# A change to a kernel

A Trainium2 kernel in Tile. Each change is traced through the code before it is run; then its result is given, and at the end why.

## The inputs

From the reference program:

~~~python
D_MODEL = 1024
BATCH = 1
SEQ = 1024
DEPTH = 2
N_META = 16
N_A_LAYERS = DEPTH // 2
N_B_LAYERS = DEPTH - N_A_LAYERS
POOL_WINDOWS = (2, 4, 8, 16)
N_POOL_GROUPS = len(POOL_WINDOWS)
POOL_GROUP_DIM = D_MODEL // N_POOL_GROUPS
HEAD_DIM = 64
N_Q_HEADS = D_MODEL // HEAD_DIM
N_KV_HEADS = max(1, N_Q_HEADS // 8)
GROUP = N_Q_HEADS // N_KV_HEADS
ATTN_DIM = N_Q_HEADS * HEAD_DIM
KV_DIM = N_KV_HEADS * HEAD_DIM
WINDOW = 128
BLOCK = 128
N_BUCKETS = 32
MAX_DISTANCE = 128
D_FF = (((8 * D_MODEL + 2) // 3 + 255) // 256) * 256
EPS = 1e-6
PAD_FRONT = (-N_META) % BLOCK
kernel_name = "yoco_pool_swa_sink_hybrid"
_drawn_inputs = setup_inputs
def setup_inputs(seed: int = 0) -> dict:
    key = jax.random.key(seed)
    ks = jax.random.split(key, 24)
    f32 = jnp.float32
    def nrm(k, shape, scale):
        return jax.random.normal(k, shape, f32) * scale
    def gain(k, shape):
        return jnp.ones(shape, f32) + 0.05 * jax.random.normal(k, shape, f32)
    return {
        "x": nrm(ks[0], (BATCH, SEQ, D_MODEL), 1.0),
        "meta_tokens": nrm(ks[1], (N_META, D_MODEL), 1.0),
        "norm_mix_pre": gain(ks[2], (DEPTH, D_MODEL)),
        "norm_mix_post": gain(ks[3], (DEPTH, D_MODEL)),
        "norm_ffn_pre": gain(ks[4], (DEPTH, D_MODEL)),
        "norm_ffn_post": gain(ks[5], (DEPTH, D_MODEL)),
        "pool_w": nrm(ks[6], (N_A_LAYERS, N_POOL_GROUPS, POOL_GROUP_DIM, POOL_GROUP_DIM), POOL_GROUP_DIM ** -0.5),
        "pool_scale": gain(ks[7], (N_A_LAYERS, D_MODEL)) + 0.05 * jax.random.normal(ks[8], (N_A_LAYERS, D_MODEL), f32),
        "kv_norm": gain(ks[9], (D_MODEL,)),
        "w_k": nrm(ks[10], (D_MODEL, KV_DIM), D_MODEL ** -0.5),
        "b_k": nrm(ks[11], (KV_DIM,), 0.02),
        "w_v": nrm(ks[12], (D_MODEL, KV_DIM), D_MODEL ** -0.5),
        "b_v": nrm(ks[13], (KV_DIM,), 0.02),
        "w_q": nrm(ks[14], (N_B_LAYERS, D_MODEL, ATTN_DIM), D_MODEL ** -0.5),
        "b_q": nrm(ks[15], (N_B_LAYERS, ATTN_DIM), 0.02),
        "w_o": nrm(ks[16], (N_B_LAYERS, ATTN_DIM, D_MODEL), ATTN_DIM ** -0.5),
        "b_o": nrm(ks[17], (N_B_LAYERS, D_MODEL), 0.02),
        "sinks": nrm(ks[18], (N_B_LAYERS, N_Q_HEADS), 0.5),
        "rel_bias": nrm(ks[19], (N_BUCKETS, N_Q_HEADS), 0.3),
        "w_gate_up": nrm(ks[20], (DEPTH, D_MODEL, 2 * D_FF), D_MODEL ** -0.5),
        "w_down": nrm(ks[21], (DEPTH, D_FF, D_MODEL), D_FF ** -0.5),
    }
def setup_inputs(seed=0):
    import zlib
    import numpy as np
    out = dict(_drawn_inputs(seed))
    spreads = {}
    factors = {'b_k': 44.238, 'b_q': 5.253, 'sinks': 8.0}
    for name, (base, spread) in spreads.items():
        noise = np.random.default_rng([zlib.crc32(name.encode()), seed]).standard_normal(out[name].shape)
        drawn = base * np.exp(spread * noise) if base else spread * noise
        out[name] = __import__('jax').numpy.asarray(drawn.astype(out[name].dtype))
    for name, factor in factors.items():
        out[name] = (out[name] * factor).astype(out[name].dtype)
    return out
~~~

## The kernel

This version passes the check below. Parts that the changes do not touch are left out, as marked.

~~~python
import math
from contextlib import ExitStack
import concourse.bass as bass
import concourse.tile as tile
from concourse import mybir
from concourse.masks import make_identity
from concourse._compat import with_exitstack
F32 = mybir.dt.float32
F32R = mybir.dt.float32r
AF = mybir.ActivationFunctionType
ALU = mybir.AluOpType
P = 128
D = 1024
NK = D // P
L = 1040
NMETA = 16
DFF = 2816
NF = DFF // P
NH = 16
EPS = 1e-6
NEG = -1.0e30
WINDOWS = (2, 4, 8, 16)
CA = ((0, 528, 264), (528, 512, 512))
CB = ((16, 512, 512), (528, 512, 512))
C3 = float(3.0 * 2.0 ** (-2.0 / 3.0))
LNA = float(math.log(2.0) / -3.0)
(V_PRE0, V_POST0, V_FPRE0, V_FPOST0, V_KV, V_PRE1, V_POST1, V_FPRE1, V_FPOST1,
 V_SCALE, V_BO, V_BQ) = (8 * i for i in range(12))
# ... lines 29 to 50 stand in the diff
            xs[st, c] = dram.tile([P, NK, CA[c][1]], F32, name=f"xs{st}{c}")
    vec = const.tile([P, NV], F32, name="vec")
    nc.sync.dma_start(vec, vecs)
    nvec = const.tile([P, NV], F32, name="nvec")
    nc.vector.tensor_scalar(nvec, vec, -1.0, None, op0=ALU.mult)
    ones = const.tile([P, P], F32, name="ones")
    nc.vector.memset(ones, 1.0 / D)
    ident = const.tile([P, P], F32, name="ident")
    make_identity(nc, ident)
    epsb = const.tile([P, 1], F32, name="epsb")
# ... lines 61 to 73 stand in the diff
        return ap if n == s else ap.rearrange("p (a b) -> p a b", b=s)
    def psv(ps, n, s):
        return ps[:, :n] if n == s else ps.rearrange("p (a b) -> p a b", b=512)[:, :, :s]
    def mm3(ps, wh, wl, xh, xl, n, s, first, last):
        subs = [(512 * i, s * i) for i in range(n // s)]
        for a, b, st, sp in ((wh, xh, first, False), (wh, xl, False, False), (wl, xh, False, last)):
            for po, xo in subs:
                nc.tensor.matmul(ps[:, po:po + s], a, b[:, xo:xo + s], start=st, stop=sp)
# ... lines 82 to 114 stand in the diff
            nc.scalar.activation(acc, src, AF.Square)
        else:
# ... lines 117 to 127 stand in the diff
            op = ALU.subtract
        else:
            nc.vector.tensor_tensor(sub2(R, s), mv, sub2(pre_nr, s), op=ALU.mult)
            mi = nc.vector.tensor_tensor(R, R, pre_nr, op=ALU.mult)
# ... lines 132 to 137 stand in the diff
        for m in range(NK):
            xl = xlp.tile([P, n], F32, tag="xl", name=name("xl"))
            nc.sync.dma_start(xl, xsrc[:, m])
            nc.vector.scalar_tensor_tensor(out=y[:, m], in0=y[:, m], scalar=vec[:, gpost + m:gpost + m + 1], in1=R,
                                           op0=ALU.mult, op1=ALU.mult)
            nc.vector.tensor_tensor(xl, xl, y[:, m], op=op)
            nc.sync.dma_start(xdst[:, m], xl)
            if hi is not None:
# ... lines 146 to 176 stand in the diff
            a = actp.tile([P, 2, 2, n], F32R, tag="act", name=name("act"))
            acts[p, c] = a
# ... lines 179 to 185 stand in the diff
                            n, s, k == 0, k == NK - 1)
                    ps.append(psv(pt, n, s))
                    if k2 == 0:
# ... lines 189 to 204 stand in the diff
                        n, s, j == 0, j == 1)
                yv = sub2(y[:, m], s)
                if p == 0:
# ... lines 208 to 258 stand in the diff
            nc.scalar.activation(sc[:rows, 2:3], sc[:rows, 2:3], AF.Exp, bias=lnab[:rows], scale=-0.5)
            nc.vector.tensor_tensor(sc[:rows, 1:2], sc[:rows, 1:2], sc[:rows, 2:3], op=ALU.mult)
            nc.vector.tensor_tensor(sc[:rows, 1:2], sc[:rows, 1:2], sc[:rows, 2:3], op=ALU.mult)
            nc.vector.scalar_tensor_tensor(out=sc[:rows, 3:4], in0=sc[:rows, 1:2], scalar=-C3, in1=sc[:rows, 2:3],
                                           op0=ALU.add, op1=ALU.mult)
            nc.scalar.activation(xr[:rows, 0], raw[:rows], AF.Copy, scale=sc[:rows, 3:4])
# ... lines 265 to 295 stand in the diff
                            off = w0 - (NMETA + P * i) + NLEAD
                            e = E[:, g, off:off + wn]
                            terms += [(xb[i][:, 0, cs], e), (xb[i][:, 1, cs], e)]
                        else:
# ... lines 300 to 319 stand in the diff
                for kc in range(2):
                    o = ((g % 2) * 2 + kc) * 256 + nb * P
                    w = wps[g // 2]
                    mm3(ps, w[:, 0, o:o + P], w[:, 1, o:o + P], ph[:, 2 * g + kc], plo[:, 2 * g + kc], n, s,
# ... lines 324 to 363 stand in the diff
                ps = bank("mm")
                for k in range(NK):
                    mm3(ps, wk[:, 0, k * P:(k + 1) * P], wk[:, 1, k * P:(k + 1) * P], hi[:, k, sl], lo[:, k, sl],
                        s, s, k == 0, k == NK - 1)
                t = tmp.tile([P, s], F32, tag="tmp", name=name("kt"))
                nc.vector.tensor_tensor(t, ps[:, :s], nra[c][:, sl], op=ALU.mult)
                nc.vector.tensor_scalar(t, t, nvec[:, V_BK:V_BK + 1], 0.125, op0=ALU.add, op1=ALU.mult)
                for kv in range(2):
                    src = t[64 * kv:64 * kv + 64]
                    own = KK[64 * kv:64 * kv + 64, kv, 0, gsl]
                    nc.scalar.copy(own, src)
                    nc.scalar.copy(KK[64 - 64 * kv:128 - 64 * kv, kv, 0, gsl], src)
# ... lines 376 to 381 stand in the diff
                        s, s, k == 0, k == NK - 1)
                if i == 0:
# ... lines 384 to 389 stand in the diff
                ps = bank("t")
                nc.tensor.transpose(ps[:rows, :P], vT[:, a - t0:a - t0 + rows], ident)
                pv = ps[:rows, :P].rearrange("p (k d) -> p k d", k=2)
                hv = V[:rows, :, 0, 64 + P * j:P + P * j]
                nc.scalar.copy(hv, pv)
# ... lines 395 to 401 stand in the diff
            sl = slice(o, o + 512)
            if j == 0:
                qs[c, hg] = wp.tile([P, 4, 512], F32R, tag="w8", name=name("qs"))
            q = qs[c, hg]
            ps = bank("mm")
            for k in range(NK):
                mm3(ps, w[:, 0, k * P:(k + 1) * P], w[:, 1, k * P:(k + 1) * P], hi[:, k, sl], lo[:, k, sl],
                    512, 512, k == 0, k == NK - 1)
            t = tmp.tile([P, 512], F32, tag="tmp", name=name("qt"))
            nc.vector.tensor_tensor(t, ps, nra[c][:, sl], op=ALU.mult)
            m = 2 * hg + j
            for e in range(2):
                hs, ls = slice(64 * e, 64 * e + 64), slice(64 - 64 * e, 128 - 64 * e)
                nb = nvec[hs, V_BQ + m:V_BQ + m + 1]
                nc.scalar.activation(q[hs, 2 * j + e], t[hs], AF.Identity, bias=nb)
                nc.vector.scalar_tensor_tensor(out=q[ls, 2 * j + e], in0=t[hs], scalar=nb,
                                               in1=q[hs, 2 * j + e].bitcast(F32), op0=ALU.add, op1=ALU.subtract)
        def attend(c, hg, b):
            kv = hg // 2
            q = qs[c, hg]
            g = 4 * c + b
            q0 = NMETA + P * g
            w0, nw = (0, 144) if g == 0 else (q0 - P, 256)
# ... lines 425 to 427 left out
            mx, nm, su, es, ri = (sm[:, i] for i in range(5))
            sk = vec[:, V_SINK + 4 * hg:V_SINK + 4 * hg + 4]
            for j in range(2):
                ps = bank("s")
                for e in range(2):
                    hd = 2 * j + e
                    for hl in range(2):
                        nc.tensor.matmul(ps[:, 256 * e:256 * e + nw], q[:, hd, P * b:P * b + P],
                                         KK[:, kv, hl, w0:w0 + nw], start=hl == 0, stop=hl == 1)
                for e in range(2):
                    hd = 2 * j + e
                    nc.vector.tensor_tensor_reduce(out=p[:, hd, :nw], in0=ps[:, 256 * e:256 * e + nw],
                                                   in1=bt[:, hd, 256 - nw:], scale=1.0,
                                                   scalar=NEG, op0=ALU.add, op1=ALU.max,
                                                   accum_out=mx[:, hd:hd + 1])
            nc.vector.tensor_tensor(mx, mx, sk, op=ALU.max)
            nc.vector.tensor_scalar(nm, mx, -1.0, None, op0=ALU.mult)
            nc.vector.tensor_tensor(es, sk, nm, op=ALU.add)
            for hd in range(4):
                nc.scalar.activation(p[:, hd, :nw], p[:, hd, :nw], AF.Exp, bias=nm[:, hd:hd + 1],
                                     accum_out=su[:, hd:hd + 1])
            nc.scalar.activation(es, es, AF.Exp)
            nc.vector.tensor_tensor(su, su, es, op=ALU.add)
            nc.vector.reciprocal(ri, su)
# ... lines 452 to 468 stand in the diff
                    es_ = slice(256 * e, 256 * e + 256)
                    for vh, ph_ in ((0, 0), (0, 1), (1, 0)):
                        nc.tensor.matmul(po[:, :256], V[:r, kv, vh, vo:vo + P], pT[:r, ph_, k, es_],
                                         start=i == 0, stop=i == 11)
                        i += 1
            if b == 0:
                os_[c, hg] = wp.tile([P, 2, 2, 512], F32R, tag="w8", name=name("oT"))
            o = os_[c, hg]
            pv = po[:, :256].rearrange("p (j t) -> p j t", j=2)
            hv = o[:, 0, :, P * b:P * b + P]
# ... lines 479 to 488 stand in the diff
                for j in range(2):
                    mm3(ps, w[j][:, 0, m * P:(m + 1) * P], w[j][:, 1, m * P:(m + 1) * P], o[:, 0, j], o[:, 1, j],
                        512, 512, j == 0, j == 1)
                if hg == 0:
# ... lines 493 to 557 stand in the diff
    v = math.log(d / 16.0) / math.log(8.0) * 16.0
    return min(31, 16 + int(v))
def _shape_constants():
    import numpy as np
    band = np.zeros((P, 4, EW), np.float32)
    mband = np.zeros((NMETA, 4, 2, 272), np.float32)
    for gi, w in enumerate(WINDOWS):
        for t in range(P):
            for dt in range(w):
                band[t, gi, NLEAD + t + dt] = -1.0 / w
            band[t, gi, NLEAD + t] += 1.0
        full = np.zeros((NMETA, 272), np.float64)
        for t in range(NMETA):
# ... lines 571 to 574 left out
        hi = np.ldexp(np.round(m * 2048.0) / 2048.0, e)
        mband[:, gi, 0] = hi.astype(np.float32)
        mband[:, gi, 1] = (full - hi).astype(np.float32)
    return band, mband
def kernel(**inputs):
# ... lines 580 to 582 left out
    I = {k: np.asarray(v) for k, v in inputs.items()}
    c = np.ascontiguousarray
    hs = np.concatenate([I["meta_tokens"], I["x"][0]], axis=0)
    band, mband = _shape_constants()
# ... lines 587 to 596 left out
    w_gu = np.stack([kblocks(I["w_gate_up"][l]).reshape(2, NF, P, NK * P).transpose(1, 0, 2, 3) for l in range(2)])
    w_qkv = np.concatenate([kblocks(I["w_q"][0]), kblocks(I["w_k"]), kblocks(I["w_v"])], axis=0)
    w_pool = I["pool_w"][0].reshape(4, 2, P, 256).transpose(2, 0, 1, 3).reshape(P, 2048)
# ... lines 600 to 603 left out
    bias = np.where(ok[:, None, :], I["rel_bias"][bk].transpose(0, 2, 1), np.float32(NEG))
# ... lines 605 to 611 left out
    args = [nc.dram_tensor(k, v.shape, mybir.dt.from_np(v.dtype), kind="ExternalInput").ap() for k, v in arrays.items()]
    args.append(nc.dram_tensor("out", (P, NK, 1024), F32, kind="ExternalOutput").ap())
# ... lines 614 to 618 left out
~~~

## The check

Each version is built for the chip and then run in the instruction-level simulator with its race detector on. The run must end, and the outputs must be finite and agree with the reference within bounds. A version can fail by a data race, a semaphore race, a deadlock, NaN or inf, wrong values, a read of memory that it has not written, or a refusal by the build. The simulator fills memory that was never written with NaN and refuses most reads of bytes that still belong to an earlier tile. Tile gives a tile its slot at its first write; tiles of one tag take their slots in the order in which the code first writes them, while other ready work may be reordered; a deadlock over slots is found when the kernel is built. The race detector takes semaphore waits and drains, with what follows from them, as order. Queue order serves between TensorE's matmuls and transposes, except in the row-tile case below; on another engine it does not order a compute instruction's write after an earlier compute instruction's read, whatever the distance. It also counts as data races, when nothing orders them, two engines on one PSUM bank and 32-partition quadrant, reads included; two matmuls from different row tiles of one tiling mode into one bank and quadrant; and two Pool instructions in which different Q7 cores both read or both write the same 16 partitions, the cores being counted from each operand's start partition. A wait on an engine's compute instruction covers its earlier compute instructions. Most reads of SBUF or PSUM bytes last written under another tensor's name are refused, padding included.

## Change 1, to the kernel above

~~~diff
--- before.py
+++ after.py
@@ -29,22 +29,27 @@
 V_BK, V_BV, V_SINK, NV = 96, 97, 98, 114
 EW = 528
 NLEAD = 144
-LOW = 800
-LOW_A = (300, 300)
-LOW_T = (400, 0)
-LOW_B = (100, 0)
 @with_exitstack
 def trunk(ctx, tc, x_tok, x_ch, w_gu, w_dn, w_qkv, w_o, w_pool, vecs, bias, band, mband, out):
     nc = tc.nc
     PSUM = bass.MemoryType.PSUM
+    cnt = [0]
+    def name(s):
+        cnt[0] += 1
+        return f"{s}_{cnt[0]}"
+    def pool(nm, bufs, side="left", space=None):
+        kw = {} if space is None else {"space": space}
+        if space is None:
+            kw["side"] = side
+        return tc.tile_pool(name=nm, bufs=bufs, reuse_waits="tile", **kw)
     dram = ctx.enter_context(tc.tile_pool(name="dram", bufs=1, space=bass.MemoryType.DRAM))
-    const = ctx.enter_context(tc.tile_pool(name="const", bufs=1))
-    big = ctx.enter_context(tc.tile_pool(name="big", bufs=4))
-    wp = ctx.enter_context(tc.tile_pool(name="wp", bufs=6))
-    rawp = ctx.enter_context(tc.tile_pool(name="rawp", bufs=2))
-    tmp = ctx.enter_context(tc.tile_pool(name="tmp", bufs=2))
-    xlp = ctx.enter_context(tc.tile_pool(name="xlp", bufs=3))
-    nrp = ctx.enter_context(tc.tile_pool(name="nrp", bufs=1))
+    const = ctx.enter_context(pool("const", 1))
+    big = ctx.enter_context(pool("big", 4))
+    wp = ctx.enter_context(pool("wp", 6))
+    rawp = ctx.enter_context(pool("rawp", 3))
+    tmp = ctx.enter_context(pool("tmp", 2))
+    xlp = ctx.enter_context(pool("xlp", 3))
+    nrp = ctx.enter_context(pool("nrp", 1))
     xs = {}
     for st in range(3):
         for c in range(2):
@@ -61,13 +66,22 @@
     nc.vector.memset(epsb, EPS)
     lnab = const.tile([P, 1], F32, name="lnab")
     nc.vector.memset(lnab, LNA)
-    def low(k=LOW):
-        return tc.high_priority(offset=-k)
+    background = []
+    def tick(k=1):
+        while k > 0 and background:
+            try:
+                next(background[0])
+                k -= 1
+            except StopIteration:
+                background.pop(0)
+    def drain():
+        tick(1 << 30)
     def lnexp_table(after):
         ld = nc.scalar.preload_act_table_set("natural_log_exp_and_others")
-        tc.add_manual_dep(ld.ins, after.ins.name,
-                          mybir.DependencyInfo(mybir.DependencyClass.NoSync, mybir.DependencyReason.DATA),
-                          reason="table for the norm")
+        if after is not None:
+            tc.add_manual_dep(ld.ins, after.ins.name,
+                              mybir.DependencyInfo(mybir.DependencyClass.NoSync, mybir.DependencyReason.DATA),
+                              reason="table for the norm")
         return ld
     def sub2(ap, s):
         n = ap.shape[-1]
@@ -82,33 +96,28 @@
     def split(hi, lo, src):
         nc.scalar.copy(hi, src)
         nc.vector.tensor_tensor(lo, src, hi.bitcast(F32), op=ALU.subtract)
-    cnt = [0]
-    def name(s):
-        cnt[0] += 1
-        return f"{s}_{cnt[0]}"
-    def load_w(src, gain=None, pool=None, tag='w8'):
+    def load_w(src, gain=None, pl=None, tag="w8"):
         raw = rawp.tile([P, 1024], F32, tag="raw", name=name("raw"))
         nc.sync.dma_start(raw, src)
         if gain is not None:
-            g = vec[:, gain:gain + NK].unsqueeze(2).to_broadcast([P, NK, P])
-            nc.gpsimd.tensor_tensor(raw.rearrange("p (k n) -> p k n", k=NK),
-                                    raw.rearrange("p (k n) -> p k n", k=NK), g, op=ALU.mult)
-        w = (pool or wp).tile([P, 2, 1024], F32R, tag=tag, name=name("w8"))
+            k = gain.shape[-1]
+            v = raw.rearrange("p (k n) -> p k n", k=k)
+            nc.gpsimd.tensor_tensor(v, v, gain.unsqueeze(2).to_broadcast([P, k, 1024 // k]), op=ALU.mult)
+        w = (pl or wp).tile([P, 2, 1024], F32R, tag=tag, name=name("w8"))
         split(w[:, 0], w[:, 1], raw)
         return w
     def rstd(msrc, n, s, h, dst, after):
         l = tmp.tile([P, n], F32, tag="sq", name=name("l"))
         lv = sub2(l, s)
-        ld = lnexp_table(after)
-        with tc.issue_after(ld.ins):
+        with tc.issue_after(lnexp_table(after).ins):
             nc.scalar.activation(lv, msrc, AF.Ln, bias=epsb)
             nc.scalar.activation(l, l, AF.Exp, bias=lnab, scale=-0.5)
         nc.vector.scalar_tensor_tensor(out=sub2(h, s), in0=msrc, scalar=EPS, in1=lv, op0=ALU.add, op1=ALU.mult)
         nc.vector.tensor_tensor(h, h, l, op=ALU.mult)
         nc.vector.scalar_tensor_tensor(out=dst, in0=h, scalar=-C3, in1=l, op0=ALU.add, op1=ALU.mult)
-    def mean_bc(ps, acc, n, s):
+    def mean_bc(ps, src, n, s, first=True, last=True):
         for i in range(n // s):
-            mi = nc.tensor.matmul(ps[:, 512 * i:512 * i + s], ones, acc[:, s * i:s * i + s], start=True, stop=True)
+            mi = nc.tensor.matmul(ps[:, 512 * i:512 * i + s], ones, src[:, s * i:s * i + s], start=first, stop=last)
         return psv(ps, n, s), mi
     def add_sq(acc, k, src):
         if k == 0:
@@ -117,11 +126,31 @@
             q = tmp.tile([P, acc.shape[-1]], F32, tag="sq", name=name("sq"))
             nc.scalar.activation(q, src, AF.Square)
             nc.vector.tensor_tensor(acc, acc, q, op=ALU.add)
-    def post_norm(y, n, s, gpost, xsrc, xdst, newps, pre_nr=None, nr_out=None, hi=None, lo=None, gpre=None):
+    def split_x(hi, lo, m, src, gpre):
+        if gpre is None:
+            split(hi[:, m], lo[:, m], src)
+        else:
+            g = vec[:, gpre + m:gpre + m + 1]
+            nc.scalar.activation(hi[:, m], src, AF.Copy, scale=g)
+            nc.vector.scalar_tensor_tensor(out=lo[:, m], in0=src, scalar=g, in1=hi[:, m].bitcast(F32),
+                                           op0=ALU.mult, op1=ALU.subtract)
+    def post_norm(y, n, s, gpost, xsrc, xdst, newps, pre_nr=None, nr_out=None, hi=None, lo=None, gpre=None,
+                  accps=None):
         acc = tmp.tile([P, n], F32, tag="acc", name=name("acc"))
-        for m in range(NK):
-            add_sq(acc, m, y[:, m])
-        mv, mi = mean_bc(newps(), acc, n, s)
+        if accps is None:
+            for m in range(NK):
+                add_sq(acc, m, y[:, m])
+                if m % 2:
+                    yield
+            mv, mi = mean_bc(newps(), acc, n, s)
+        else:
+            ps = accps()
+            for m in range(NK):
+                q = tmp.tile([P, n], F32, tag="sq", name=name("sq"))
+                nc.scalar.activation(q, y[:, m], AF.Square)
+                mv, mi = mean_bc(ps, q, n, s, m == 0, m == NK - 1)
+                if m % 2:
+                    yield
         R = nrp.tile([P, n], F32, tag="R", name=name("R"))
         if pre_nr is None:
             rstd(mv, n, s, acc, R, mi)
@@ -132,6 +161,7 @@
             rstd(R, n, n, acc, R, mi)
             nc.vector.tensor_tensor(R, R, pre_nr, op=ALU.mult)
             op = ALU.add
+        yield
         acc2 = None
         if nr_out is not None:
             acc2 = tmp.tile([P, n], F32, tag="acc", name=name("acc2"))
@@ -146,31 +176,34 @@
                 split_x(hi, lo, m, xl, gpre)
             if nr_out is not None:
                 add_sq(acc2, m, xl)
+            yield
         if nr_out is not None:
             mv, mi = mean_bc(newps(), acc2, n, s)
-            nro = nr_out()
-            rstd(mv, n, s, acc2, nro, mi)
-            return nro
-    def split_x(hi, lo, m, src, gpre):
-        if gpre is None:
-            split(hi[:, m], lo[:, m], src)
-        else:
-            g = vec[:, gpre + m:gpre + m + 1]
-            nc.scalar.activation(hi[:, m], src, AF.Copy, scale=g)
-            nc.vector.scalar_tensor_tensor(out=lo[:, m], in0=src, scalar=g, in1=hi[:, m].bitcast(F32),
-                                           op0=ALU.mult, op1=ALU.subtract)
-    def load_x(src, n, gpre):
-        hi = big.tile([P, NK, n], F32R, tag="big", name=name("xh"))
-        lo = big.tile([P, NK, n], F32R, tag="big", name=name("xlo"))
+            rstd(mv, n, s, acc2, nr_out(), mi)
+            yield
+    def load_x(hi, lo, src, n, gpre):
         for m in range(NK):
             xl = xlp.tile([P, n], F32, tag="xl", name=name("xl"))
             nc.sync.dma_start(xl, src[:, m])
             split_x(hi, lo, m, xl, gpre)
-        return hi, lo
-    def newnr(c, n):
-        return nrp.tile([P, n], F32, tag=f"nr{c}", name=name("nr"))
-    def ffn(layer, chunks, xg, nr, ypool, actp, pps, done):
-        acts, dws, ys = {}, {}, {}
+            yield
+    def newbig(n, dt=F32R):
+        return big.tile([P, NK, n], dt, tag="big", name=name("big"))
+    def nr_tile(store, c, n):
+        def f():
+            store[c] = nrp.tile([P, n], F32, tag=f"nr{c}", name=name("nr"))
+            return store[c]
+        return f
+    def ffn(layer, chunks, xg, nr, newy, actp, ppsg, ppsd, done, before):
+        acts, dws, ys, gws = {}, {}, {}, {}
+        npair = NF // 2
+        def gu_load(p):
+            for j in range(2):
+                for k2 in range(2):
+                    gws[p, j, k2] = load_w(w_gu[layer, 2 * p + j, k2])
+        def dn_load(p):
+            for j in range(2):
+                dws[p, j] = load_w(w_dn[layer, (2 * p + j) * P:(2 * p + j + 1) * P, :])
         def gu(p, c):
             _, n, s = chunks[c]
             hi, lo = xg[c]
@@ -179,7 +212,7 @@
             for j in range(2):
                 ps = []
                 for k2, tg in enumerate("gu"):
-                    pt = pps.tile([P, 1024], F32, tag=tg, name=name(tg), bufs=1)
+                    pt = ppsg.tile([P, 1024], F32, tag=tg, name=name(tg), bufs=1)
                     w = gws[p, j, k2]
                     for k in range(NK):
                         mm3(pt, w[:, 0, k * P:(k + 1) * P], w[:, 1, k * P:(k + 1) * P], hi[:, k], lo[:, k],
@@ -189,16 +222,18 @@
                         t = tmp.tile([P, n], F32, tag="tmp", name=name("t"))
                         nc.vector.tensor_tensor(sub2(t, s), ps[0], sub2(nr[c], s), op=ALU.mult)
                         nc.scalar.activation(t, t, AF.Silu, scale=-1.0)
+                    if (p, j, k2) != (npair - 1, 1, 1) or c == 0:
+                        tick(3)
                 nc.vector.tensor_tensor(sub2(t, s), ps[1], sub2(t, s), op=ALU.mult)
                 split(a[:, j, 0], a[:, j, 1], t)
         def dn(p, c):
             _, n, s = chunks[c]
             if p == 0:
-                ys[c] = ypool.tile([P, NK, n], F32, tag="y", name=name("y"))
+                ys[c] = newy(c, n)
             y = ys[c]
             a = acts.pop((p, c))
             for m in range(NK):
-                pt = pps.tile([P, 1024], F32, tag="d", name=name("d"), bufs=2)
+                pt = ppsd.tile([P, 1024], F32, tag="d", name=name("d"), bufs=2)
                 for j in range(2):
                     w = dws[p, j]
                     mm3(pt, w[:, 0, m * P:(m + 1) * P], w[:, 1, m * P:(m + 1) * P], a[:, j, 0], a[:, j, 1],
@@ -208,51 +243,53 @@
                     nc.scalar.copy(yv, psv(pt, n, s))
                 else:
                     nc.vector.tensor_tensor(yv, psv(pt, n, s), yv, op=ALU.add)
-        gws = {}
-        npair = NF // 2
-        for p in range(npair):
-            for c in range(2):
-                if c == 0:
-                    for j in range(2):
-                        for k2 in range(2):
-                            gws[p, j, k2] = load_w(w_gu[layer, 2 * p + j, k2])
-                gu(p, c)
-                if c == 1:
-                    for j in range(2):
-                        dws[p, j] = load_w(w_dn[layer, (2 * p + j) * P:(2 * p + j + 1) * P, :])
-                    if p == npair - 1:
-                        break
-                    dn(p, 0)
-                elif p > 0:
-                    dn(p - 1, 1)
-                if p == npair - 1 and c == 0:
-                    for j in range(2):
-                        dws[p, j] = load_w(w_dn[layer, (2 * p + j) * P:(2 * p + j + 1) * P, :])
-                    dn(p, 0)
-                    done(0, ys[0])
-                    gu(p, 1)
-                    dn(p, 1)
-                    done(1, ys[1])
-                    break
-    nr = {}
-    xg = {}
-    with tc.tile_pool(name="ypA", bufs=2, reuse_waits="tile") as ypool, \
-            tc.tile_pool(name="actA", bufs=2, reuse_waits="tile") as actp, \
-            tc.tile_pool(name="ppsA", bufs=2, space=PSUM, reuse_waits="tile") as pps:
+                tick()
+        for p in range(npair - 1):
+            gu_load(p)
+            gu(p, 0)
+            if p > 0:
+                dn(p - 1, 1)
+            dn_load(p)
+            if p == 0:
+                dn(p, 0)
+                before()
+                gu(p, 1)
+            else:
+                gu(p, 1)
+                dn(p, 0)
+        p = npair - 1
+        gu_load(p)
+        gu(p, 0)
+        dn(p - 1, 1)
+        dn_load(p)
+        dn(p, 0)
+        done(0, ys[0])
+        gu(p, 1)
+        dn(p, 1)
+        done(1, ys[1])
+    nr, nra, xg, xa = {}, {}, {}, {}
+    y1p = pool("y1A", 1, "right")
+    y1pool = y1p.__enter__()
+    y0p = pool("y0A", 1, "right")
+    y0pool = y0p.__enter__()
+    with pool("actA", 2) as actp, pool("ppA_g", 1, space=PSUM) as ppsg, pool("ppA_d", 2, space=PSUM) as ppsd:
         def newd():
-            return pps.tile([P, 1024], F32, tag="d", name=name("d"), bufs=2)
-        wps = []
-        xb = {}
+            return ppsd.tile([P, 1024], F32, tag="d", name=name("d"), bufs=2)
+        lnexp_table(None)
+        xta = y1pool.tile([P, 4, 1024], F32, tag="y", name="xta")
         E = actp.tile([P, 4, EW], F32R, tag="act", name="E")
-        Ef = ypool.tile([P, 4, EW], F32, tag="y", name="Ef")
-        M = []
+        Ef = y0pool.tile([P, 4, EW], F32, tag="y", name="Ef")
+        M, xb, xt = [], {}, {}
+        def token_load(i):
+            rows = NMETA if i < 0 else P
+            r0 = 0 if i < 0 else NMETA + P * i
+            xt[i] = rawp.tile([P, 1024], F32, tag="raw", name=name("xt")) if i < 0 else xta[:, i % 4]
+            nc.sync.dma_start(xt[i][:rows], x_tok[r0:r0 + rows, :])
         def token_block(i):
             rows = NMETA if i < 0 else P
-            r0 = 0 if i < 0 else NMETA + P * i
-            raw = rawp.tile([P, 1024], F32, tag="raw", name=name("xt"))
-            nc.sync.dma_start(raw[:rows], x_tok[r0:r0 + rows, :])
+            raw = xt[i]
             xr = wp.tile([P, 2, 1024], F32R, tag="w8", name=name("xr"))
-            sc = const.tile([P, 4], F32, tag="sc", name=name("sc"), bufs=3)
+            sc = const.tile([P, 4], F32, tag="sc", name=name("sc"), bufs=4)
             nc.scalar.activation(xr[:rows, 1], raw[:rows], AF.Square, accum_out=sc[:rows, 0:1])
             nc.vector.tensor_scalar(sc[:rows, 1:2], sc[:rows, 0:1], 1.0 / D, EPS, op0=ALU.mult, op1=ALU.add)
             nc.scalar.activation(sc[:rows, 2:3], sc[:rows, 1:2], AF.Ln)
@@ -265,31 +302,14 @@
             nc.vector.scalar_tensor_tensor(out=xr[:rows, 1], in0=raw[:rows], scalar=sc[:rows, 3:4],
                                            in1=xr[:rows, 0].bitcast(F32), op0=ALU.mult, op1=ALU.subtract)
             xb[i] = xr
-        for c in range(2):
-            t0, n, s = CA[c]
-            for i in ([-1, 0, 1, 2, 3] if c == 0 else [4, 5, 6, 7]):
-                token_block(i)
-                if i == -1:
-                    nc.sync.dma_start(Ef, band)
-                    nc.vector.tensor_copy(E, Ef)
-                    for g in range(4):
-                        mf = xlp.tile([NMETA, 2, 272], F32, tag="xl", name=name("mf"))
-                        nc.sync.dma_start(mf, mband[:, g])
-                        mr = tmp.tile([NMETA, 2, 272], F32R, tag=("tmp", "tmp", "acc", "acc")[g], name=name("mr"))
-                        nc.vector.tensor_copy(mr, mf)
-                        M.append(mr)
-            ph = big.tile([P, NK, n], F32R, tag="big", name=name("ph"))
-            plo = big.tile([P, NK, n], F32R, tag="big", name=name("plo"))
-            for cb in range(NK):
-                g = cb // 2
+        def band_window(c, wi, ph, plo):
+            k = 2 * c + wi
+            w0 = 0 if k == 0 else NMETA + 256 * k
+            wn = 272 if k == 0 else 256
+            for g in range(4):
                 ps = newd()
-                gain = vec[:, V_PRE0 + cb:V_PRE0 + cb + 1]
-                cs = slice(cb * P, (cb + 1) * P)
-                for wi in range(2):
-                    k = 2 * c + wi
-                    w0 = 0 if k == 0 else NMETA + 256 * k
-                    wn = 272 if k == 0 else 256
-                    o = ps[:, 512 * wi:512 * wi + wn]
+                for q in range(2):
+                    cs = slice((2 * g + q) * P, (2 * g + q + 1) * P)
                     terms = []
                     for i in (2 * k - 1, 2 * k, 2 * k + 1):
                         if i >= 0:
@@ -300,20 +320,16 @@
                             xm = xb[-1]
                             terms += [(xm[:NMETA, 0, cs], M[g][:, 0]), (xm[:NMETA, 1, cs], M[g][:, 0]),
                                       (xm[:NMETA, 0, cs], M[g][:, 1])]
-                    for q, (a, b) in enumerate(terms):
-                        nc.tensor.matmul(o, a, b, start=q == 0, stop=q == len(terms) - 1)
-                if c == 0:
-                    evs = [(ps[:, :272], slice(0, 272), 272), (ps[:, 512:768], slice(272, 528), 256)]
-                else:
-                    evs = [(psv(ps, 512, 256), slice(0, 512), 256)]
-                for pv, sl, ss in evs:
-                    hv, lv = sub2(ph[:, cb, sl], ss), sub2(plo[:, cb, sl], ss)
-                    nc.scalar.activation(hv, pv, AF.Copy, scale=gain)
-                    nc.vector.scalar_tensor_tensor(out=lv, in0=pv, scalar=gain, in1=hv.bitcast(F32),
-                                                   op0=ALU.mult, op1=ALU.subtract)
-            if c == 0:
-                wps = [load_w(w_pool[:, i * 1024:(i + 1) * 1024], None, *((actp, 'act') if i == 0 else (wp, 'w8'))) for i in range(2)]
-            y = ypool.tile([P, NK, n], F32, tag="y", name=name("yp"))
+                    for z, (a, b) in enumerate(terms):
+                        nc.tensor.matmul(ps[:, 512 * q:512 * q + wn], a, b, start=z == 0, stop=z == len(terms) - 1)
+                pv = ps.rearrange("p (a b) -> p a b", b=512)[:, :, :wn]
+                o = w0 - CA[c][0]
+                hv = ph[:, 2 * g:2 * g + 2, o:o + wn]
+                nc.scalar.copy(hv, pv)
+                nc.vector.tensor_tensor(plo[:, 2 * g:2 * g + 2, o:o + wn], pv, hv.bitcast(F32), op=ALU.subtract)
+                tick()
+        def pool_linear(c, ph, plo, y, wps):
+            _, n, s = CA[c]
             for m in range(NK):
                 g, nb = m // 2, m % 2
                 ps = newd()
@@ -324,40 +340,86 @@
                         kc == 0, kc == 1)
                 nc.scalar.activation(sub2(y[:, m], s), psv(ps, n, s), AF.Copy,
                                      scale=vec[:, V_SCALE + m:V_SCALE + m + 1])
-            hi = big.tile([P, NK, n], F32R, tag="big", name=name("xgh"))
-            lo = big.tile([P, NK, n], F32R, tag="big", name=name("xgl"))
-            nr[c] = post_norm(y, n, s, V_POST0, x_ch[:, :, t0:t0 + n], xs[0, c], newd, None, lambda: newnr(c, n), hi, lo,
-                              V_FPRE0)
-            xg[c] = (hi, lo)
-        xa = {}
-        nra = {}
+                tick()
+        for i in (-1, 0, 1, 2):
+            token_load(i)
+            if i == 0:
+                nc.sync.dma_start(Ef, band)
+                for g in range(4):
+                    mf = xlp.tile([NMETA, 2, 272], F32, tag="xl", name=name("mf"))
+                    nc.sync.dma_start(mf, mband[:, g])
+                    mr = tmp.tile([NMETA, 2, 272], F32R, tag=("tmp", "tmp", "acc", "acc")[g], name=name("mr"))
+                    nc.gpsimd.tensor_copy(mr, mf)
+                    M.append(mr)
+                nc.vector.tensor_copy(E, Ef)
+        token_load(3)
+        for i in (-1, 0, 1):
+            token_block(i)
+        ph, plo = newbig(528), newbig(528)
+        band_window(0, 0, ph, plo)
+        for i in (2, 3):
+            token_block(i)
+        band_window(0, 1, ph, plo)
+        wps = [load_w(w_pool[:, i * 1024:(i + 1) * 1024], vec[:, V_PRE0 + 4 * i:V_PRE0 + 4 * i + 4],
+                      *((actp, "act") if i == 0 else (wp, "w8"))) for i in range(2)]
+        for i in (4, 5, 6, 7):
+            token_load(i)
+        y0 = y0pool.tile([P, NK, 528], F32, tag="y", name="yp0")
+        pool_linear(0, ph, plo, y0, wps)
+        for i in (4, 5, 6, 7):
+            token_block(i)
+        xg[0] = (newbig(528), newbig(528))
+        background.append(post_norm(y0, 528, 264, V_POST0, x_ch[:, :, 0:528], xs[0, 0], newd, None,
+                                    nr_tile(nr, 0, 528), *xg[0], V_FPRE0,
+                                    accps=lambda: ppsg.tile([P, 1024], F32, tag="g", name=name("g"), bufs=1)))
+        tick(5)
+        ph, plo = newbig(512), newbig(512)
+        band_window(1, 0, ph, plo)
+        band_window(1, 1, ph, plo)
+        y1 = y1pool.tile([P, NK, 512], F32, tag="y", name="yp1")
+        pool_linear(1, ph, plo, y1, wps)
+        drain()
+        xg[1] = (newbig(512), newbig(512))
+        background.append(post_norm(y1, 512, 512, V_POST0, x_ch[:, :, 528:], xs[0, 1], newd, None,
+                                    nr_tile(nr, 1, 512), *xg[1], V_FPRE0))
         def done_a(c, y):
             _, n, s = CA[c]
-            hi = lo = None
             if c == 0:
-                hi = big.tile([P, NK, n], F32R, tag="big", name=name("xah"))
-                lo = big.tile([P, NK, n], F32R, tag="big", name=name("xal"))
-                xa[0] = (hi, lo)
-            with low(LOW_A[c]):
-                nra[c] = post_norm(y, n, s, V_FPOST0, xs[0, c], xs[1, c], newd, nr[c], lambda: newnr(c, n), hi, lo)
-        ffn(0, CA, xg, nr, ypool, actp, pps, done_a)
-    with tc.tile_pool(name="att", bufs=2, reuse_waits="tile") as att, \
-            tc.tile_pool(name="wpb", bufs=2, reuse_waits="tile") as wpb, \
-            tc.tile_pool(name="ppsB", bufs=2, space=PSUM, reuse_waits="tile") as pps:
+                xa[0] = (newbig(n), newbig(n))
+                background.append(post_norm(y, n, s, V_FPOST0, xs[0, 0], xs[1, 0], newd, nr[0],
+                                            nr_tile(nra, 0, n), *xa[0]))
+                tick(5)
+        ya_ffn = {}
+        def newy_a(c, n):
+            ya_ffn[c] = (y0pool, y1pool)[c].tile([P, NK, n], F32, tag="y", name=name("y"))
+            return ya_ffn[c]
+        ffn(0, CA, xg, nr, newy_a, actp, ppsg, ppsd, done_a, drain)
+        drain()
+    y0p.__exit__(None, None, None)
+    wpb = []
+    with pool("att", 2) as att, pool("pp_t", 2, space=PSUM) as pp_t, pool("pp_mm", 2, space=PSUM) as pp_mm, \
+            pool("pp_o", 2, space=PSUM) as pp_o, pool("pp_s", 2, space=PSUM) as pp_s:
+        banks = {"t": pp_t, "mm": pp_mm, "o": pp_o, "s": pp_s}
         def bank(tag):
-            return pps.tile([P, 512], F32, tag=tag, name=name(tag), bufs=2)
+            return banks[tag].tile([P, 512], F32, tag=tag, name=name(tag))
+        def newmm():
+            return bank("mm")
+        def wpool():
+            return wpb[0] if wpb else wp
+        background.append(post_norm(ya_ffn[1], 512, 512, V_FPOST0, xs[0, 1], xs[1, 1], newmm, nr[1],
+                                    nr_tile(nra, 1, 512)))
         KK = big.tile([P, 2, 2, L], F32R, tag="big", name="KK")
         V = att.tile([P, 2, 2, 9 * P + 64], F32R, tag="V", name="V", bufs=1)
         for kv in range(2):
             for hl in range(2):
                 nc.gpsimd.memset(V[:, kv, hl, 0:9 * P].rearrange("p (a b) -> p a b", b=P)[:, :, 0:64].bitcast(F32), 0.0)
                 nc.gpsimd.memset(V[:, kv, hl, 9 * P:9 * P + 64].bitcast(F32), 0.0)
-        def kv_proj(c):
+        def kv_load():
+            g = vec[:, V_KV:V_KV + NK]
+            return load_w(w_qkv[8], g, wpool()), load_w(w_qkv[9], g, wpool())
+        def kv_proj(c, wk, wv):
             t0, n, s = CA[c]
             hi, lo = xa[c]
-            wk = load_w(w_qkv[8], V_KV)
-            wv = load_w(w_qkv[9], V_KV)
-            vT = []
             for i in range(n // s):
                 sl = slice(i * s, (i + 1) * s)
                 gsl = slice(t0 + i * s, t0 + (i + 1) * s)
@@ -376,6 +438,7 @@
                     for q in range(2):
                         nc.vector.tensor_tensor(KK[64 * q:64 * q + 64, kv, 1, gsl], src, own.bitcast(F32),
                                                 op=ALU.subtract)
+                tick()
                 ps = bank("mm")
                 for k in range(NK):
                     mm3(ps, wv[:, 0, k * P:(k + 1) * P], wv[:, 1, k * P:(k + 1) * P], hi[:, k, sl], lo[:, k, sl],
@@ -384,6 +447,7 @@
                     vT = tmp.tile([P, n], F32, tag="tmp", name=name("vt"))
                 nc.vector.tensor_tensor(vT[:, sl], ps[:, :s], nra[c][:, sl], op=ALU.mult)
                 nc.scalar.activation(vT[:, sl], vT[:, sl], AF.Identity, scale=-1.0, bias=vec[:, V_BV:V_BV + 1])
+                tick()
             for j in (range(0, 5) if c == 0 else range(5, 9)):
                 a = 0 if j == 0 else NMETA + P * (j - 1)
                 rows = NMETA if j == 0 else P
@@ -395,7 +459,7 @@
                 nc.vector.tensor_tensor(V[:rows, :, 1, 64 + P * j:P + P * j], pv, hv.bitcast(F32), op=ALU.subtract)
         qs, os_, ya, bs = {}, {}, {}, {}
         def q_load(c, hg):
-            return [load_w(w_qkv[2 * hg + j], V_PRE1, wpb) for j in range(2)]
+            return [load_w(w_qkv[2 * hg + j], vec[:, V_PRE1:V_PRE1 + NK], wpool()) for j in range(2)]
         def q_proj(c, hg, j, w):
             hi, lo = xa[c]
             o = NMETA if c == 0 else 0
@@ -452,17 +516,17 @@
             for hd in range(4):
                 nc.vector.tensor_scalar(p[:, hd, :nw], p[:, hd, :nw], ri[:, hd:hd + 1], None, op0=ALU.mult)
             pT = wp.tile([P, 2, 2, 512], F32R, tag="w8", name=name("pT"))
-            ks = [nw - P, P]
+            ks = [(nw - P, 0), (P, nw - P)]
             for k in range(2):
                 ps = bank("t")
-                r = ks[k]
+                r, o = ks[k]
                 for i, hd in enumerate((0, 2, 1, 3)):
-                    nc.tensor.transpose(ps[:r, i * P:(i + 1) * P], p[:, hd, k * r if k == 0 else nw - P:(r if k == 0 else nw)], ident)
+                    nc.tensor.transpose(ps[:r, i * P:(i + 1) * P], p[:, hd, o:o + r], ident)
                 split(pT[:r, 0, k], pT[:r, 1, k], ps[:r])
             po = bank("o")
             i = 0
             for k in range(2):
-                r = ks[k]
+                r = ks[k][0]
                 vb = g + k
                 for e in range(2):
                     vo = 64 + P * vb if e == 0 else P * vb
@@ -479,10 +543,10 @@
             nc.scalar.copy(hv, pv)
             nc.vector.tensor_tensor(o[:, 1, :, P * b:P * b + P], pv, hv.bitcast(F32), op=ALU.subtract)
         def o_load(c, hg):
-            return [load_w(w_o[(2 * hg + j) * P:(2 * hg + j + 1) * P, :], None, wpb) for j in range(2)]
+            return [load_w(w_o[(2 * hg + j) * P:(2 * hg + j + 1) * P, :], None, wpool()) for j in range(2)]
         def o_proj(c, hg, ms, w):
             if hg == 0 and 0 in ms:
-                ya[c] = big.tile([P, NK, 512], F32, tag="big", name=name("ya"))
+                ya[c] = newbig(512, F32)
             o, y = os_[c, hg], ya[c]
             for m in ms:
                 ps = bank("mm")
@@ -493,65 +557,85 @@
                     nc.scalar.activation(y[:, m], ps, AF.Identity, bias=vec[:, V_BO + m:V_BO + m + 1])
                 else:
                     nc.vector.tensor_tensor(y[:, m], ps, y[:, m], op=ALU.add)
-        def newmm():
-            return bank("mm")
         units = [(c, hg) for c in range(2) for hg in range(4)]
-        def start_unit(u, w, j):
-            c, hg = u
-            if j == 0 and hg == 0:
-                if c == 1:
-                    xa[1] = load_x(xs[1, 1], 512, None)
-                kv_proj(c)
-            q_proj(c, hg, j, w[j])
-        def fin(u):
-            c, hg = u
-            if hg == 3:
-                src = xs[1, c][:, :, NMETA:] if c == 0 else xs[1, c]
-                dst = xs[2, c][:, :, NMETA:] if c == 0 else xs[2, c]
-                with low(LOW_T[c]):
-                    nr[c] = post_norm(ya[c], 512, 512, V_POST1, src, dst, newmm, None, lambda: newnr(c, 512))
+        res = [(xs[1, 0][:, :, NMETA:], xs[2, 0][:, :, NMETA:]), (xs[1, 1], xs[2, 1])]
         def bias_load(u):
             c, hg = u
             bs[u] = att.tile([P, 4, 256], F32, tag="bias", name=name("bias"))
             nc.sync.dma_start(bs[u], bias[:, 4 * hg:4 * hg + 4, :])
+        wkv = kv_load()
         w = q_load(*units[0])
         bias_load(units[0])
+        kv_proj(0, *wkv)
         for j in range(2):
-            start_unit(units[0], w, j)
+            q_proj(0, 0, j, w[j])
+            tick(2)
         for i, u in enumerate(units):
             nxt = units[i + 1] if i + 1 < len(units) else None
             prv = units[i - 1] if i > 0 else None
             attend(*u, 0)
+            if nxt == (1, 0):
+                xa[1] = (newbig(512), newbig(512))
+                background.append(load_x(*xa[1], xs[1, 1], 512, None))
+            if i == len(units) - 1:
+                xg[0] = (newbig(512), newbig(512))
+                background.append(load_x(*xg[0], res[0][1], 512, V_FPRE1))
+            tick(2)
             if prv:
                 wo = o_load(*prv)
                 o_proj(*prv, range(0, 4), wo)
+            tick(2)
             attend(*u, 1)
+            tick(2)
             if prv:
                 o_proj(*prv, range(4, 8), wo)
-                fin(prv)
+            if prv == (0, 3):
+                background.append(post_norm(ya[0], 512, 512, V_POST1, *res[0], newmm, None, nr_tile(nr, 0, 512)))
             if nxt:
                 w = q_load(*nxt)
                 bias_load(nxt)
-                start_unit(nxt, w, 0)
+                if nxt == (1, 0):
+                    wkv = kv_load()
+                    drain()
+                    kv_proj(1, *wkv)
+                q_proj(*nxt, 0, w[0])
+            tick(2)
             attend(*u, 2)
+            tick(2)
             if nxt:
-                start_unit(nxt, w, 1)
+                q_proj(*nxt, 1, w[1])
             attend(*u, 3)
+            if i == 0:
+                drain()
+                y1p.__exit__(None, None, None)
+                wpb_g = pool("wpb", 2, "right")
+                wpb.append(wpb_g.__enter__())
+            tick(2)
         wo = o_load(*units[-1])
         o_proj(*units[-1], range(8), wo)
-        fin(units[-1])
-    with tc.tile_pool(name="ypB", bufs=2, reuse_waits="tile") as ypool, \
-            tc.tile_pool(name="actB", bufs=2, reuse_waits="tile") as actp, \
-            tc.tile_pool(name="ppsC", bufs=2, space=PSUM, reuse_waits="tile") as pps:
+        drain()
+    wpb_g.__exit__(None, None, None)
+    with pool("actB", 2) as actp, pool("ppB_g", 1, space=PSUM) as ppsg, pool("ppB_d", 2, space=PSUM) as ppsd, \
+            pool("yB", 2, "right") as ypool:
         def newd():
-            return pps.tile([P, 1024], F32, tag="d", name=name("d"), bufs=2)
-        srcs = [xs[2, 0][:, :, NMETA:], xs[2, 1]]
-        for c in range(2):
-            xg[c] = load_x(srcs[c], 512, V_FPRE1)
+            return ppsd.tile([P, 1024], F32, tag="d", name=name("d"), bufs=2)
+        xg[1] = (newbig(512), ypool.tile([P, NK, 512], F32R, tag="y", name="xg1lo"))
+        background.append(post_norm(ya[1], 512, 512, V_POST1, *res[1], newd, None, nr_tile(nr, 1, 512),
+                                    *xg[1], V_FPRE1))
+        def newy_b(c, n):
+            return ypool.tile([P, NK, n], F32, tag="y", name=name("y")) if c == 0 else newbig(n, F32)
         def done_b(c, y):
-            with low(LOW_B[c]):
-              post_norm(y, 512, 512, V_FPOST1, srcs[c], out[:, :, 512 * c:512 * c + 512], newd, nr[c])
-        ffn(1, CB, xg, nr, ypool, actp, pps, done_b)
+            acc = None
+            if c == 1:
+                drain()
+                acc = lambda: ppsg.tile([P, 1024], F32, tag="g", name=name("g"), bufs=1)
+            background.append(post_norm(y, 512, 512, V_FPOST1, res[c][1], out[:, :, 512 * c:512 * c + 512], newd,
+                                        nr[c], accps=acc))
+            if c == 0:
+                tick(5)
+            else:
+                drain()
+        ffn(1, CB, xg, nr, newy_b, actp, ppsg, ppsd, done_b, drain)
 def _bucket(d):
     if d < 16:
         return d
~~~

### Trace

1. Hunks in the diff's order.
- The `low` priorities go; a `pool` helper adds sides and `reuse_waits`; `rawp` goes from 2 to 3.
- `background`, `tick` and `drain` run generators between steps of the main trace; `lnexp_table` takes None.
- `load_w` takes a gain AP and a pool `pl`; `mean_bc` takes first/last flags.
- `post_norm` and `load_x` become generators; `accps` accumulates squares in PSUM.
- `ffn` is reordered, with `ppsg` (g, u) and `ppsd` (d, 2 slots).
- Phase A gets `y0pool` and `y1pool` on the right side, `xta`, `band_window`, `pool_linear`, and the pre-norm gain folded into `w_pool`.
- Attention gets four PSUM pools, `wpool()`, `kv_load`, and a late `wpb` of 2 slots on the right.
- Phase B puts `xg1lo` in `yB` and the second y in `big`.

2. Space in phase A, in bytes per partition: `big` 4×16896 = 67584, `wp` 6×8192 = 49152, `rawp` 12288, `tmp` 2×(2176+2176+2112) = 12928, `xlp` 6528, `nrp` 6336, `const` about 2176. That is 156992. With y1 16384, y0 16896 and act 16896 it is 207168, against about 212,800. Attention has lines left out (`p`, `sm`), so its total is not closed exactly. Phase B adds 16384 + 32768, giving 206144. PSUM is 2+2+4 banks in phases A and B, and 8 in attention. The right side nests: y1, y0, y0 out, y1 out, `wpb` in, `wpb` out.

3. Is the gain fold right? `w_pool` columns are blocks of 256 in the order (g, kc). Half i holds blocks 4i to 4i+3, and `vec[:, V_PRE0 + 4 * i:V_PRE0 + 4 * i + 4]` broadcasts over 1024/4 = 256 columns. Partition p of block 2g+kc is that block's channel p, so the gain meets the same channel. Token mixing commutes with a channel gain.

4. Does `xta` get overwritten early? Tokens 4 to 7 go into `xta[:, i % 4]`, traced after `token_block(0..3)` read them. It is one tile, so the write after read is tracked. The `w8` tiles: -1, 0, 1, 2, 3 and `wps[1]` fill six slots. Blocks 4 to 7 take the slots of -1, 0, 1 and 2, all finished with after `band_window(0, 1)`. Tile 3 stays for k = 2. Nothing waits on a later reader.

5. Generators in phase A. `post_norm` has 4+1+8+1 = 14 yields. `tick(5)` reaches the end of the first rstd, so xg[0]'s tiles are first written after `ph`/`plo` of chunk 1 begin. Those take big slots 3 and 4, and xg[0] takes the slots of chunk 0's `ph`/`plo`. `before()` drains before `gu(0, 1)` reads `nr[1]`. The accumulation in "g" uses start at m = 0 and stop at m = 7, each half in its own bank. `acc` is first written as `h` inside rstd, before it is read.

6. `mr` is now copied by `nc.gpsimd.tensor_copy(mr, mf)`: both are SBUF, which GpSimd may access, and 16 partitions start at 0. The folded gain on GpSimd also touches only SBUF.

7. `big` in attention: KK, xa[0] twice and ya[0] make four. xa[1] follows xa[0], whose last reader `q_proj(0, 3, 1, …)` is traced at i = 2. ya[1] is first written at i = 5, when about 8 of the 14 yields of `post_norm(ya[0])` have run. Do the remaining ones need something behind ya[1]? Its m = 3..7 steps use xl, sq, acc and R, not "mm"; they are ready work and release ya[0]. That closes without a cycle.

8. `wpool()`: `return wpb[0] if wpb else wp`. At startup `wpb` is empty, so `kv_load` and `q_load` take four of the six slots in `wp`. At i = 0, after `attend(*u, 3)`, `wpb_g = pool("wpb", 2, "right")` is entered. From then on every `load_w` through `wpool()` shares two slots of tag `w8`.

9. Middle trip, i = 1: `wo = o_load(*prv)` takes both slots; both o_proj halves read them; `w = q_load(*nxt)` then takes both; `q_proj` j = 0 and j = 1 read them before the next `o_load`. Two slots suffice.

10. Trip i = 3, u = (0, 3), nxt = (1, 0). `wo` is finished by `o_proj(*prv, range(4, 8), wo)`. Then `w = q_load(*nxt)` writes w[0] and w[1], filling both slots. Then `wkv = kv_load()` calls `load_w(w_qkv[8], g, wpool())` and `load_w(w_qkv[9], g, wpool())`: a third and a fourth tile of the tag. `wk` needs w[0] released, and w[0]'s reader is `q_proj(*nxt, 0, w[0])`, traced after `kv_proj(1, *wkv)`. `wv` needs w[1], read by `q_proj(*nxt, 1, w[1])`, later still, after `attend(*u, 2)`.

11. Could the scheduler lift q_proj above kv_proj? q_proj reads xa[1], nra[1] and w, none of them from kv_proj, so data alone would allow it. But both use `ps = bank("mm")`. Tiles of one tag are first written in code order, so kv_proj's first "mm" tile precedes q_proj's. Its first matmul reads `wk`, through `mm3(ps, wk[:, 0, …], …)`.

12. The cycle: `wk` waits for a `w8` slot in `wpb`; the slot waits for q_proj(1, 0, 0)'s matmuls; those write an "mm" tile that must follow kv_proj's; kv_proj's matmul waits for `wk`. No other tile in `wpb` can free a slot, as w[0] and w[1] hold both. Before the change kv_proj took its weights from `wp` and q_load from `wpb`, so the cycle is new.

13. Remaining places. At i = 7 xg[0] takes xa[1]'s slots, free after `q_proj(1, 3, …)`. `background` is first in, first out, so xs[2, 0] is written before `load_x` reads it. In phase B xg[1] takes KK's slot and `xg1lo` one of the two in `yB`; the second y takes ya[1]'s after its norm drains. These hold together.

14. Weighing: step 12 does not depend on timing, and slot cycles are found while the kernel is built, before any value is computed. Nothing earlier in the trace shows a refusal. The forecast is a deadlock over the two `wpb` slots at the start of the second chunk.

Verdict before the run: it deadlocks (chance of passing: 5 in 100).

### Result

The version deadlocked.

~~~text
DeadlockException: Deadlock detected!
Tile xl_1006_9435 (needed by I-9436, InstDMACopy from kernel.py::170) is waiting for a slot of tag 'xl' of pool 'xlp' (bufs=3); all of that tag's slots are held by xl_983_9309, xl_993_9376, xl_995_9384.
Tile w8_882_8603 (needed by I-8604, InstTensorCopy from kernel.py::97) is waiting for a slot of tag 'w8' of pool 'wpb' (bufs=2); all of that tag's slots are held by w8_877_8589, w8_879_8595.
Tile raw_927_8949 (needed by I-8950, InstDMACopy from kernel.py::101) is waiting for a slot of tag 'raw' of pool 'rawp' (bufs=3); all of that tag's slots are held by raw_881_8600, raw_883_8606, raw_925_8944.
Tile bias_1030_9571 (needed by I-9572, InstDMACopy from kernel.py::565) is waiting for a slot of tag 'bias' of pool 'att' (bufs=2); all of that tag's slots are held by bias_880_8598, bias_949_9090.
If the tiles on a line above must be live at the same time, raise bufs= for their tag or give some of them another tag.
  line 698, in kernel: with tile.TileContext(nc, schedule_with_timeline_sim=True) as tc:
~~~

## Trying a fix

Steps 10 to 12 found this fault. The second line of the message shows it: `w8_882`, the tile for `wk`, waits in `wpb` (bufs=2) behind `w8_877` and `w8_879`, which `q_load` wrote. A repair must let `kv_proj(1, *wkv)` read its weights before `q_load` claims slots.

~~~diff
--- before.py
+++ after.py
@@ -593,5 +593,4 @@
                 background.append(post_norm(ya[0], 512, 512, V_POST1, *res[0], newmm, None, nr_tile(nr, 0, 512)))
             if nxt:
-                w = q_load(*nxt)
                 bias_load(nxt)
                 if nxt == (1, 0):
@@ -599,4 +598,5 @@
                     drain()
                     kv_proj(1, *wkv)
+                w = q_load(*nxt)
                 q_proj(*nxt, 0, w[0])
             tick(2)
~~~

At i = 3 `wk` and `wv` take the slots of the finished `wo`; `kv_proj` reads them, and `q_load` then reuses them. Every release is traced before the write that needs it. Pool sizes stay as they are. The main risk is a fault that the deadlock hid: `ya[1]` needs the slot of `ya[0]` while m = 3..7 of its norm are untraced, though these need no "mm" tile. Races and values in the large change are also still untested. Chance of passing: 77 in 100.

The patched version passed the check.

The run confirms that loading `wk` and `wv` first removes the deadlock; it was not on a chip. The patch cures the fault and gives up loading `w` for (1, 0) ahead of `kv_proj`.

"The second line of the message" is the third printed line. "must let" is too strong: `wp` for the pair is an untested alternative. "Every release" holds for `wpb`, not for `ya[0]`, as the forecast says.

## Why change 1 failed

The deciding rules come from the checker's description: a tile waits for a slot of its tag, and tiles of one tag are first written in code order. A load can thus never get a slot whose release must come after that load's own reader.

Before the change, `kv_proj` loaded from `wp` while `q_load` used `wpb`, so the two pairs of weights never competed for a `w8` slot.

On a chip. The build stops while the instructions are being ordered, so no program exists and nothing reaches a chip.

The trace in hindsight. Steps 8 to 12 decided it, above all 10 and 11: four `w8` tiles for two slots, and the shared "mm" tag that keeps `q_proj` behind `kv_proj`. The message bears out step 10; it names no "mm" tile, so step 11 rests on the code and the write-order rule.

Step 2 is false in "`nrp` 6336": R and nr0 are 2112 bytes each, nr1 is 512 columns or 2048, so 6272. Its totals fall by 64: 156928, 207104 and, in phase B, 206080, all still under about 212,800.

Step 2's attention total rested on left-out lines; the patched version settles that it fits. That version also keeps the arrangements of steps 5, 7 and 13, so they hold in the check.

To carry over. When a load is moved to a pool where another load has the same tag, count the tiles live together at each call site. Check whether the use that frees a slot must follow, through data or through the write order of any shared tag, the use that waits for it.
